# A change to a kernel

A Trainium2 kernel in raw Bass. Each change is traced through the code before it is run; then its result is given, and at the end why.

## The inputs

From the reference program:

~~~python
D_MODEL = 2048
BATCH = 1
SEQ = 256
DEPTH = 2
D_CONV = 512
D_HGRN = 768
D_RET = 768
D_MIX = D_CONV + D_HGRN + D_RET
CONV_WIDTH = 31
HGRN_HEAD_DIM = 128
HGRN_HEADS = D_HGRN // HGRN_HEAD_DIM
RET_HEAD_DIM = 128
RET_HEADS = D_RET // RET_HEAD_DIM
CHUNK = 64
D_FF = 4 * D_MODEL
ROPE_BASE = 10000.0
LN_EPS = 1e-5
DEEPNORM_ALPHA = (2.0 * DEPTH) ** 0.25
DEEPNORM_BETA = (8.0 * DEPTH) ** -0.25
SPLITS = (D_CONV, D_CONV,
          D_HGRN, D_HGRN, D_HGRN, D_HGRN,
          D_RET, D_RET, D_RET, D_RET)
D_IN = sum(SPLITS)
HEAD_DIM = 128
GRID_W = 64
NA_HEADS = 6
NA_WIN_H = 8
NA_WIN_W = 16
DN_HEADS = 6
DN_CONV = 5
DN_CHUNK = 64
MEM_HEADS = 4
MEM_LEN = 256
DIFF_HEADS = 6
DIFF_VDIM = 2 * HEAD_DIM
Q_BLOCK = 128
ROPE_THETA = 10000.0
EPS = 1e-6
N_EVEN = (DEPTH + 1) // 2
N_ODD = DEPTH // 2
NA_W = NA_HEADS * HEAD_DIM
DN_W = DN_HEADS * HEAD_DIM
MEM_W = MEM_HEADS * HEAD_DIM
DIFF_W = DIFF_HEADS * DIFF_VDIM
MIX_W = NA_W + DN_W + MEM_W
def setup_inputs(seed=0):
    out = dict(first_inputs(seed))
    for name, value in second_inputs(seed + 1).items():
        if name != "x":
            out[name + "_2"] = value
    return out
def setup_inputs(seed=0):
    import zlib
    import numpy as np
    out = dict(_drawn_inputs(seed))
    spreads = {}
    factors = {'b_dw': 5.812,
     'conv_ln_g': 8.0,
     'conv_ln_b': 8.0,
     'hgrn_lb': 8.0,
     'hgrn_norm_g': 8.0,
     'ret_gn_g': 8.0,
     'ret_gn_b': 8.0,
     'mem_norm_g_2': 8.0,
     'na_q_norm_2': 8.0,
     'na_k_norm_2': 8.0,
     'na_rpb_2': 8.0,
     'dn_dt_bias_2': 8.0,
     'dn_out_norm_2': 3.271,
     'e_mem_q_norm_2': 8.0,
     'e_mem_k_norm_2': 8.0,
     'df_q_norm_2': 7.211,
     'df_k_norm_2': 8.0,
     'df_subln_2': 12.714,
     'o_mem_q_norm_2': 8.0,
     'o_mem_k_norm_2': 8.0}
    for name, (base, spread) in spreads.items():
        noise = np.random.default_rng([zlib.crc32(name.encode()), seed]).standard_normal(out[name].shape)
        drawn = base * np.exp(spread * noise) if base else spread * noise
        out[name] = __import__('jax').numpy.asarray(drawn.astype(out[name].dtype))
    for name, factor in factors.items():
        out[name] = (out[name] * factor).astype(out[name].dtype)
    return out
~~~

## The kernel

This version passes the check below. Parts that the changes do not touch are left out, as marked.

~~~python
import math
import numpy as np
import concourse.bass as bass
from concourse import mybir
F32 = mybir.dt.float32
F32R = mybir.dt.float32r
I32 = mybir.dt.int32
ACT = mybir.ActivationFunctionType
ALU = mybir.AluOpType
AX_X = mybir.AxisListType.X
P = 128
SEQ = 256
TT = SEQ // P
D = 2048
KT = D // P
NC = 512
D_FF = 8192
DEPTH = 2
HEADS = 6
HD = 128
HALF = HD // 2
HW = HEADS * HD
CONV_C = 512
CONV_W = 31
D_IN = 2 * CONV_C + 8 * HW
LN_EPS = 1e-5
EPS = 1e-6
ALPHA = (2.0 * DEPTH) ** 0.25
BLOCKS = 8
KB = KT // BLOCKS
AHEAD = 6
class Count:
    def __init__(self, sem, made=0):
        self.sem = sem
        self.made = self.first = made
        self.seen = {}
    def up(self, n=1):
        self.made += n
        return self.sem, n
    def now(self):
        return self.sem, self.made
    def next(self, who, n=1):
        self.seen[who] = self.seen.get(who, self.first) + n
        return self.sem, self.seen[who]
# ... lines 45 to 58 left out
def constants():
# ... lines 60 to 68 left out
    c0 = np.clip(c - 8, 0, 48)
# ... lines 70 to 79 left out
def set_up(nc, dram, out):
# ... lines 81 to 98 left out
    k.a_hi = sb("a_hi", 80 * K, [P, KT, SEQ], F32R)
    k.a_lo = sb("a_lo", 96 * K, [P, KT, SEQ], F32R)
# ... lines 101 to 109 left out
    k.ident, k.tri, k.tri_t, k.ones = (k.square[:, n, :] for n in range(4))
    k.small, k.small_end = t0 + 2 * K, t0 + 4 * K
    k.stats = small("stats", [P, TT, D // NC, 6])
    k.mv = small("mv", [P, TT, 2])
    k.rstd = small("rstd", [P, TT])
    k.eps = small("eps", [P, 2])
# ... lines 116 to 123 left out
    k.gain = sb("gain", t0 + 5 * K, [P, D])
    k.shift = sb("shift", t0 + 13 * K, [P, D])
    k.t1 = t0 + 5 * K
    k.t2 = t0 + 21 * K
    k.ps_unit = nc.alloc_psum_tensor("ps_unit", [P, 2, TT, NC], F32)
    k.ps = nc.alloc_psum_tensor("ps_mix", [P, 4, NC], F32)
    def count(*names):
        return (Count(nc.alloc_semaphore(name)) for name in names)
# ... lines 132 to 135 left out
    k.count, k.later, k.taken_over = count, later, []
    k.raw_ready = [nc.alloc_semaphore(f"raw_ready{j}") for j in range(BLOCKS)]
    k.hi_ready = nc.alloc_semaphore("hi_ready")
    k.lo_ready = nc.alloc_semaphore("lo_ready")
    k.block_done = nc.alloc_semaphore("block_done")
    k.evacuated = nc.alloc_semaphore("evacuated")
    k.block0 = dict.fromkeys(("sp", "act", "dve", "pe", "pool"), 0)
# ... lines 143 to 146 left out
    k.stats_ready = nc.alloc_semaphore("stats_ready")
    k.stats_units = 0
    k.consts_in, k.row_in, k.eps_set, k.turn_source = count("consts_in", "row_in", "eps_set", "turn_source")
# ... lines 150 to 155 stand in the diff
    first = k.block0["sp"]
    k.block0["sp"] += units * BLOCKS
    with sp.Fori(0, units // 2) as i:
        for s in range(2):
            sp_unit(sp, k, weights, 0, i * (2 * BLOCKS) + first, s, i * (2 * NC) + (column + s * NC))
def sp_first_units(sp, k, x, weights):
    w = weights.rearrange("(kt p) n -> p kt n", p=P)
    for c in range(CONV_UNITS * BLOCKS):
        j, at = c % BLOCKS, c // BLOCKS * NC
        if c % 2 == 0 and c // 2 < D // NC:
            cols = slice(c // 2 * NC, (c // 2 + 1) * NC)
            sp.dma_start(k.x[:, :, cols], tokens(x)[:, :, cols]).then_inc(*k.x_in[c // 2].up(16))
        sp.wait_ge(k.block_done, c + 1)
        sp.dma_start(k.raw[:, j], w[:, KB * j:KB * (j + 1), at:at + NC]).then_inc(k.raw_ready[j], 16)
    k.block0["sp"] += CONV_UNITS * BLOCKS
def sp_unit(sp, k, weights, row, b0, s, column):
    w = weights[row:row + D, :].rearrange("(kt p) n -> p kt n", p=P)
    for j in range(BLOCKS):
        sp.wait_ge(k.block_done, b0 + (s * BLOCKS + j + 1))
        sp.dma_start(k.raw[:, j], w[:, KB * j:KB * (j + 1), bass.ds(column, NC)]).then_inc(k.raw_ready[j], 16)
def act_split(act, k, b0, c):
    j = c % BLOCKS
    act.wait_ge(k.raw_ready[j], b0 * 2 + 16 * (c // BLOCKS + 1))
    k.nc.scalar.activation(k.w_hi[:, j], k.raw[:, j], ACT.Copy).then_inc(k.hi_ready, 1)
def dve_split(dve, k, b0, c):
# ... lines 181 to 201 stand in the diff
    pairs = units // 2
    if tile:
        pe_turn_start(pe, k, tile)
        for c in range(2 * BLOCKS):
            if c < BLOCKS:
                pe_turn_step(pe, k, tile, c)
            pe_block(pe, k, first, c, k.a_hi, k.a_lo)
        first += 2 * BLOCKS
        pairs -= 1
    if pairs:
        with pe.Fori(0, pairs) as i:
            for c in range(2 * BLOCKS):
                pe_block(pe, k, i * (2 * BLOCKS) + first, c, k.a_hi, k.a_lo)
def split_units(eng, k, who, split, units, take=None, last=False):
    first = k.block0[who]
    k.block0[who] += units * BLOCKS
    pairs = units // 2
    def pair(b0, i, ending):
        for s in range(2):
            for c in range(AHEAD, AHEAD + BLOCKS):
                if take and c == AHEAD + BLOCKS - 1:
                    take(b0, s, i)
                if not (ending and s == 1 and c >= BLOCKS):
                    split(eng, k, b0, s * BLOCKS + c)
    loops = pairs - 1 if last else pairs
    if loops:
        with eng.Fori(0, loops) as i:
            pair(i * (2 * BLOCKS) + first, i, False)
    if last:
        pair(first + loops * 2 * BLOCKS, loops, True)
def no_blocks(n):
    pass
class Meanwhile:
    def __init__(self, eng, k, who, block, units, take=None):
        self.eng, self.k, self.block, self.take = eng, k, block, take
        self.ahead = 0 if who == "pe" else AHEAD
        self.first = k.block0[who]
        k.block0[who] += units * BLOCKS
        self.done, self.blocks = 0, units * BLOCKS
    def __call__(self, n):
        for _ in range(n):
# ... lines 243 to 254 left out
    def evacuated(self, units):
        return self.k.evacuated, 2 * BLOCKS + self.first + units * BLOCKS
def wait_unit(eng, k, b0, s):
    eng.wait_ge(k.block_done, b0 + (s + 2) * BLOCKS)
def act_take_proj(act, k, column=0):
    def take(b0, s, i):
        wait_unit(act, k, b0, s)
        k.nc.scalar.activation(k.proj[:, :, bass.ds(i * (2 * NC) + (column + s * NC), NC)], k.ps_unit[:, s],
                               ACT.Copy).then_inc(k.evacuated, BLOCKS)
    return take
def dve_take_residual(dve, k):
# ... lines 266 to 276 stand in the diff
    last.then_inc(k.stats_ready, 1)
def pe_turn_bank(pe, k, tile, g):
    pe.wait_ge(*k.turn_source.next("pe"))
    if g >= 4:
        pe.wait_ge(*k.turn_lo.next("pe bank"))
    bank = k.ps[:, g % 4, :].rearrange("p (a s) -> p a s", a=KB)
# ... lines 283 to 285 left out
    last.then_inc(*k.turned.up())
def pe_turn_start(pe, k, tile):
    for g in range(4):
        pe_turn_bank(pe, k, tile, g)
def pe_turn_step(pe, k, tile, j):
    for g in ((), (4,), (5,), (6, 7))[j] if j < 4 else ():
        pe_turn_bank(pe, k, tile, g)
    pe.wait_ge(*k.turn_lo.next("pe"))
    if j == BLOCKS - 1:
        k.turn_lo.next("pe bank", 4)
def pe_turn_end(pe, k):
    pe.wait_ge(*k.turn_lo.next("pe", BLOCKS))
    k.turn_lo.next("pe bank", 4)
def act_turn_bank(act, k, g):
    act.wait_ge(*k.turned.next("act"))
    k.nc.scalar.activation(k.a_hi[:, KB * g:KB * (g + 1), :],
                           k.ps[:, g % 4, :].rearrange("p (a s) -> p a s", a=KB), ACT.Copy).then_inc(*k.turn_hi.up())
def act_turn(act, k):
    for g in range(BLOCKS):
        act_turn_bank(act, k, g)
def dve_turn_bank(dve, k, g):
    dve.wait_ge(*k.turn_hi.next("dve"))
    part = slice(KB * g, KB * (g + 1))
    k.nc.vector.tensor_tensor(k.a_lo[:, part, :], k.ps[:, g % 4, :].rearrange("p (a s) -> p a s", a=KB),
                              k.a_hi[:, part, :].bitcast(F32), ALU.subtract).then_inc(*k.turn_lo.up())
def dve_turn_behind(dve, k):
    def after(chunk):
        banks = range(2 * chunk - 2, 2 * chunk) if chunk else ()
        for g in (*banks, *((6, 7) if chunk == D // NC - 1 else ())):
            dve_turn_bank(dve, k, g)
    return after
# ... lines 317 to 319 left out
def pool_rows(pool, k, *rows):
    for row, to in zip(rows, (k.gain, k.shift)):
        pool.dma_start(to[:], row.partition_broadcast(P)).then_inc(*k.row_in.up(16))
def no_step(chunk):
    pass
def dve_layer_norm(dve, k, units, done, run=no_blocks, after=no_step):
    v = k.nc.vector
    k.stats_units += units
    dve.wait_ge(k.stats_ready, k.stats_units)
    for t in range(TT):
        last = v.bn_aggr(k.mv[:, t, :], k.stats[:, t].rearrange("p c s -> p (c s)"))
    last.then_inc(*k.aggregated.up())
    run(2)
    dve.wait_ge(*k.root.next("dve"))
    v.reciprocal(k.rstd[:], k.rstd[:]).then_inc(*k.dve_step.up())
    dve.wait_ge(*k.row_in.next("dve", 32))
    dve.wait_ge(*k.dve_step.now())
    for c in range(D // NC):
        cols = slice(c * NC, (c + 1) * NC)
# ... lines 339 to 350 left out
def act_sqrt_table(k):
    k.nc.scalar.activation(k.warm[:], k.eps[:, 0:1], ACT.Sqrt)
def act_layer_norm(act, k):
# ... lines 354 to 363 stand in the diff
    first = k.block0["sp"]
    k.block0["sp"] += FF_GROUPS * FF_UNITS * BLOCKS
    w2_groups = w2.rearrange("(q kt p) n -> p q kt n", kt=KT, p=P)
    w1_rows = w1.rearrange("(kt p) n -> p kt n", p=P)
    with sp.Fori(0, FF_GROUPS) as q:
        b0 = q * (FF_UNITS * BLOCKS) + first
        for u in range(FF_UNITS):
            for j in range(BLOCKS):
                rows = slice(KB * j, KB * (j + 1))
                if u < 4:
                    src = w1_rows[:, rows, bass.ds(q * D + u * NC, NC)]
                else:
# ... lines 376 to 382 stand in the diff
    def turn(n, u):
        pe.wait_ge(k.relu2_ready, n + (u + 3))
        pe.wait_ge(k.f_lo_ready, n + (u + 1))
        for kt in range(4):
            bank = k.ps[:, 2 * (u % 2) + kt // 2, :].rearrange("p (a s) -> p a s", a=2)
            for t in range(TT):
                last = k.nc.tensor.transpose(bank[:, kt % 2, t * P:(t + 1) * P],
                                             k.relu2[:, u % 2, t, kt * P:(kt + 1) * P], k.ident)
        last.then_inc(k.f_turned, 1)
    def group(q, g0, between=None):
        b0 = q * (FF_UNITS * BLOCKS) + (first + g0 * FF_UNITS * BLOCKS)
# ... lines 394 to 399 stand in the diff
                if j == 4 and 1 <= u <= 4:
                    turn(n, u - 1)
                if u == 4 and j == 6:
                    pe.wait_ge(k.f_lo_ready, n + 6)
# ... lines 404 to 423 stand in the diff
            for j in range(AHEAD, AHEAD + 4):
                act_split(act, k, b0, u * BLOCKS + j)
                if between:
                    between(u, j - AHEAD)
            if 1 <= u <= 4:
# ... lines 429 to 434 stand in the diff
                    between(u, j - AHEAD)
            if u < 4:
# ... lines 437 to 446 stand in the diff
    done = layer * FF_GROUPS * 4
    with pool.Fori(0, FF_GROUPS) as q:
        b0 = q * (FF_UNITS * BLOCKS) + first
        n = q * 4 + done
        for u in range(4):
            pool.wait_ge(k.evacuated, b0 + (u + 3) * BLOCKS)
# ... lines 453 to 463 stand in the diff
            for j in range(AHEAD, AHEAD + 4):
                dve_split(dve, k, b0, u * BLOCKS + j)
                if between:
                    between(u, j - AHEAD)
            if 1 <= u <= 4:
                dve.wait_ge(k.f_hi_ready, n + u)
# ... lines 470 to 485 stand in the diff
LEVELS = 7
# ... lines 487 to 491 left out
def first_mix_tile(k):
    def tile(kt, t):
        at = P * kt if kt < 4 else HQ + P * (kt - 4) if kt < 10 else RQ + P * (kt - 10)
        return k.proj[:, t, at:at + P]
    return tile
def first_buffers(k):
# ... lines 498 to 533 left out
    count = k.count
# ... lines 535 to 569 left out
        last = v.tensor_scalar(k.cos[:, t, :], k.inv_freq[:], k.pos_f[:, t:t + 1], None, ALU.mult)
# ... lines 571 to 575 left out
    first, second = 6.28125, 2029 / 2.0 ** 20
    for part in (first, second, 2 * math.pi - first - second):
# ... lines 578 to 601 left out
    for t, first, end in ((0, 0, 4), (1, 4, LEVELS)):
# ... lines 603 to 622 left out
        last = k.nc.tensor.transpose(k.ps[:, 0, c * 32:(c + 1) * 32], k.conv_rows[:, c * P:(c + 1) * P],
                                     k.ident[0:CONV_W + 1, 0:CONV_W + 1])
# ... lines 625 to 672 left out
        last = v.bn_aggr(k.conv_mv[:, t, :], k.conv_stats[:, t, :])
# ... lines 674 to 685 left out
        last = v.scalar_tensor_tensor(y, y, k.conv_rstd[:, t:t + 1], k.conv_shift[:], ALU.mult, ALU.add)
# ... lines 687 to 906 left out
        last = v.tensor_tensor(yt, yt, k.h_ms[:, t * HEADS:(t + 1) * HEADS].unsqueeze(2).to_broadcast([P, HEADS, HD]),
                               ALU.mult)
# ... lines 909 to 930 left out
        last = g.tensor_tensor(x2, x2, w1, ALU.add)
# ... lines 932 to 1025 left out
        last = v.bn_stats(k.r_stats[:, n, :], o[:, n, :])
    step(last)
    for n in range(TT * HEADS):
        last = v.bn_aggr(k.r_mv[:, n, :], k.r_stats[:, n, :])
# ... lines 1030 to 1055 left out
MW = MEM_HEADS * HD
# ... lines 1057 to 1063 left out
DIFF_W = DIFF_MAPS * HD
# ... lines 1065 to 1069 left out
OQ, OK, OV, OG = (n * DIFF_W for n in range(4))
# ... lines 1071 to 1076 left out
    k.normed_x = k.sb("normed_x", k.p0, [P, TT, D])
# ... lines 1078 to 1084 left out
    k.ss = small("ss", [P, TT, 2])
# ... lines 1086 to 1147 left out
    count, later = k.count, k.later
# ... lines 1149 to 1156 left out
    k.square_sum, k.rms_root, k.gw_hi_ready, k.gw_lo_ready, k.gates_done = \
# ... lines 1158 to 1192 left out
        last = k.nc.scalar.activation(junk[:, t, :], src[:, t, :], ACT.Square, accum_out=k.ss[:, t, 0:1])
# ... lines 1194 to 1197 left out
def dve_mean_square(dve, k, units):
    v = k.nc.vector
    k.stats_units += units
    dve.wait_ge(k.stats_ready, k.stats_units)
    for t in range(TT):
        last = v.bn_aggr(k.mv[:, t, :], k.stats[:, t].rearrange("p c s -> p (c s)"))
    last.then_inc(*k.dve_step.up())
    dve.wait_ge(*k.dve_step.now())
    v.tensor_tensor(k.ss[:, :, 0], k.mv[:, :, 0], k.mv[:, :, 0], ALU.mult).then_inc(*k.dve_step.up())
    dve.wait_ge(*k.dve_step.now())
    v.tensor_tensor(k.ss[:, :, 0], k.ss[:, :, 0], k.mv[:, :, 1], ALU.add).then_inc(*k.aggregated.up())
def act_root_mean_square(act, k):
    act_sqrt_table(k)
    act.wait_ge(*k.aggregated.next("act"))
    k.nc.scalar.activation(k.ss[:, :, 1], k.ss[:, :, 0], ACT.Sqrt, bias=k.eps[:, 1:2]).then_inc(*k.rms_root.up())
def dve_rms(dve, k, src, dst, gain, run=no_blocks, after=no_step):
    v = k.nc.vector
    dve.wait_ge(*k.rms_root.next("dve"))
    v.reciprocal(k.ss[:, :, 1], k.ss[:, :, 1]).then_inc(*k.dve_step.up())
    dve.wait_ge(*k.dve_step.now())
    for c in range(D // NC):
        cols = slice(c * NC, (c + 1) * NC)
        for t in range(TT):
            last = v.scalar_tensor_tensor(dst[:, t, cols], src[:, t, cols], k.ss[:, t, 1:2], gain[:, cols],
                                          ALU.mult, ALU.mult)
        last.then_inc(*k.turn_source.up(2))
        run(1)
        after(c)
# ... lines 1226 to 1232 left out
        cols = slice(c * NC, (c + 1) * NC)
# ... lines 1234 to 1256 left out
def act_memory(act, k):
    def between(u, j):
        if (u, j) == (3, 2):
            act.wait_ge(*k.aggregated.next("act"))
            k.nc.scalar.activation(k.mem_root[:], k.mem_root[:], ACT.Sqrt, bias=k.eps[:, 1:2]).then_inc(*k.root.up())
        elif u == 5:
            act_turn_bank(act, k, j)
    return between
def pe_memory(pe, k):
    def tile(kt, t):
        return k.mem[:, t, kt * P:(kt + 1) * P]
    def between(u, j):
        if u == 5:
            pe_turn_bank(pe, k, tile, j)
    return between
# ... lines 1272 to 1277 left out
        last = k.nc.tensor.matmul(out, k.gw_hi[:, kt, :], k.a_lo[:, kt, :], start=False, stop=kt == KT - 1)
# ... lines 1279 to 1282 left out
        last = k.nc.tensor.transpose(k.ps[:, t, 0:DN_GATES], k.gate_rows[:, t * P:(t + 1) * P],
                                     k.ident[0:DN_GATES, 0:DN_GATES])
# ... lines 1285 to 1312 left out
    _, att_e, att_t = arrays
# ... lines 1314 to 1377 left out
    att_s, _, _ = arrays
    def output(n):
        _, _, _, _, gate, out = maps[n]
# ... lines 1381 to 1403 left out
    last = bias[:, :, :, GRID - 1:]
    return bass.AP(last.tensor, last.offset, [list(step) for step in last.ap[:-1]] + [[-1, GRID]])
# ... lines 1406 to 1455 left out
    part = k.head_ss[:, :, first:first + n]
    k.nc.scalar.activation(part, part, ACT.Sqrt, scale=1.0 / HD, bias=k.eps[:, 1:2]).then_inc(*k.heads_rooted.up())
def dve_divide(dve, k, first, n):
    dve.wait_ge(*k.heads_rooted.next("dve"))
    part = k.head_ss[:, :, first:first + n]
# ... lines 1461 to 1487 left out
    for part in range(3):
# ... lines 1489 to 1508 left out
        last = a.activation(k.dn_sq[:, t, :], k.proj[:, t, DQ:DQ + 2 * HW], ACT.Square)
# ... lines 1510 to 1532 left out
        last = tensor.transpose(k.ps[:, 3, c * DN_TAPS:(c + 1) * DN_TAPS], k.dn_rows[:, c * P:(c + 1) * P],
                                k.ident[0:DN_TAPS, 0:DN_TAPS])
# ... lines 1535 to 1547 left out
    for part in range(3):
# ... lines 1549 to 1597 left out
    for part in range(3):
# ... lines 1599 to 1624 left out
        last = v.tensor_reduce(k.head_ss[:, t, 0:DIRS], k.dn_sq[:, t, :].rearrange("p (n e) -> p n e", n=DIRS), AX_X, ALU.add)
# ... lines 1626 to 1631 left out
        last = scale_heads(k, k.proj, DQ, DIRS, 0, t)
# ... lines 1633 to 1637 left out
        last = v.tensor_scalar(k.att_gain[:, n:n + 1], k.att_gain[:, n:n + 1], k.att_gain[:, n + 1:n + 2], HD ** -0.5,
                               ALU.mult, ALU.mult)
# ... lines 1640 to 1642 left out
    bias = k.na_bias[:].rearrange("p h t r c -> p (h t r) c")
# ... lines 1644 to 1650 left out
        last = scale_heads(k, k.proj, MQ, MEM_HEADS, E_MQ, t)
# ... lines 1652 to 1660 left out
    for first, n, src in even_sources(k):
# ... lines 1662 to 1676 left out
    for first, n, src in even_sources(k):
# ... lines 1678 to 1722 left out
    for t, first, end in ((0, 0, 4), (1, 4, LEVELS)):
# ... lines 1724 to 1727 left out
        last = g.tensor_tensor(gate, gate, k.dn_norm[:].unsqueeze(1).to_broadcast([P, HEADS, HD]), ALU.mult)
# ... lines 1729 to 1811 left out
    def group(count, kept, g, left, right, turn=False):
        nonlocal banks
        if readers[banks % 4]:
            pe.wait_ge(*readers[banks % 4])
        out = bank_of(k, banks)
        for x in range(4):
            n = 4 * g + x
            if turn:
                last = tensor.transpose(out[:, x, :], left[:, n, :], k.ident)
            else:
                last = tensor.matmul(out[:, x, :], left[:, n, :], right[:, n, :], start=True, stop=True)
        last.then_inc(*count.up())
        readers[banks % 4] = kept.next("issued")
        banks += 1
# ... lines 1826 to 1880 left out
        last = v.tensor_scalar(k.dn_outside[:, d, :], tri, -1.0, 1e30, ALU.add, ALU.mult)
# ... lines 1882 to 1924 left out
    def by_token(to, scale, tile, out=out):
# ... lines 1926 to 1937 left out
        last = v.scalar_tensor_tensor(k.dn_r[:, n, :], out[:, n, :], k.dn_ecum[:, 1 - d, n:n + 1],
                                      k.proj[:, 1 - d, DV + h * HD:DV + (h + 1) * HD], ALU.mult, ALU.subtract)
# ... lines 1940 to 1951 left out
        last = v.tensor_reduce(k.dn_ms[:, t, :], k.dn_a[:, t, dirs(1), :], AX_X, ALU.add)
# ... lines 1953 to 1962 left out
def even_mix_tile(k):
    def tile(kt, t):
        at = NQ + P * kt if kt < HEADS else DG + P * (kt - HEADS) if kt < 2 * HEADS else MQ + P * (kt - 2 * HEADS)
        return k.proj[:, t, at:at + P]
    return tile
# ... lines 1968 to 1985 left out
def rotate_in_place(own, k, which, at, step, tiles=range(TT), run=no_blocks):
# ... lines 1987 to 1998 left out
        last = own.tensor_tensor(x2, x2, w1, ALU.add)
# ... lines 2000 to 2009 left out
    rotate_in_place(k.nc.gpsimd, k, 1, OK, step, tiles=(1,)).then_inc(*k.o_keys.up())
# ... lines 2011 to 2013 left out
        bank = (k.o_turn_kept.made - k.o_turn_kept.first) % 4
# ... lines 2015 to 2077 left out
        cols = k.proj[:, :, OG + h * 2 * HD:OG + (h + 2) * 2 * HD]
# ... lines 2079 to 2140 left out
def dve_odd_attention(dve, k, run):
# ... lines 2142 to 2149 left out
    for which in range(2):
        for n, (x, part) in enumerate(((0, 0), (1, 1), (1, 0), (0, 1))):
            gain = k.o_gain[:, which, part * HALF:(part + 1) * HALF].unsqueeze(1).to_broadcast([P, TT, HALF])
# ... lines 2153 to 2162 left out
        last = scale_heads(k, k.proj, MQ, MEM_HEADS, SS_MQ, t)
# ... lines 2164 to 2166 left out
        last = v.tensor_tensor(mem_q, mem_q, k.o_mem_gain[:].unsqueeze(1).to_broadcast([P, MEM_HEADS, HD]), ALU.mult)
# ... lines 2168 to 2185 left out
    rotate_in_place(v, k, 1, OK, step, tiles=(0,), run=run).then_inc(*k.o_keys.up())
# ... lines 2187 to 2217 left out
    for h in range(HEADS):
        if h % 2 == 0:
            dve.wait_ge(*k.o_gate_done.next("dve"))
        cols = slice(h * 2 * HD, (h + 1) * 2 * HD)
# ... lines 2222 to 2226 left out
    def tile(kt, t):
        at = OV + P * kt if kt < DIFF_MAPS else MG + P * (kt - DIFF_MAPS)
        return k.proj[:, t, at:at + P]
    return tile
CONV_UNITS = 2 * CONV_C // NC
IN_UNITS, OUT_UNITS, MEM_UNITS = D_IN // NC, D // NC, 4 * MW // NC
ODD_UNITS = 4 * DIFF_W // NC
# ... lines 2234 to 2236 left out
def x_tile(k):
    return lambda kt, t: k.x[:, t, kt * P:(kt + 1) * P]
def rows_tile(buffer):
    return lambda kt, t: buffer[:, t, kt * P:(kt + 1) * P]
def tokens(ap):
    return ap.rearrange("(t p) d -> p t d", p=P)
def two_blocks_kernel(nc, dram, out):
# ... lines 2244 to 2247 left out
    with nc.Block() as block:
        @block.sync
        def _(sp):
# ... lines 2251 to 2269 left out
            for c in range(OUT_UNITS):
                sp.wait_ge(k.stats_ready, FIRST_SUMS + OUT_UNITS + c + 1)
                cols = slice(c * NC, (c + 1) * NC)
                sp.dma_start(tokens(k.out[0])[:, :, cols], k.x[:, :, cols]).then_inc(*k.stored.up(16))
            sp.wait_ge(*k.stored.now())
        @block.gpsimd
        def _(pool):
            pool.sem_inc(k.relu2_ready, 2)
            nc.gpsimd.memset(k.eps[:, 0:1], LN_EPS)
            nc.gpsimd.memset(k.eps[:, 1:2], EPS).then_inc(*k.eps_set.up())
# ... lines 2280 to 2282 left out
            for l in range(DEPTH):
                if l:
                    pool.wait_ge(*k.turned.next("pool", BLOCKS))
                pool_first_rows(pool, k, l)
                pool_hgrn(pool, k)
                pool_retention(pool, k, l)
# ... lines 2289 to 2294 stand in the diff
                    pool.dma_start(k.mem_gain[:], d["mem_norm_g_2"].partition_broadcast(P)).then_inc(*k.mem_in.up(16))
                k.block0["pool"] += (IN_UNITS + OUT_UNITS) * BLOCKS
# ... lines 2297 to 2302 left out
            pool.wait_ge(*k.turned.next("pool", 2 * BLOCKS))
            pool_even_rows(pool, k)
            pool_delta(pool, k)
            pool.wait_ge(*k.turned.next("pool", BLOCKS))
            pool_rows(pool, k, d["o_ln_g_2"][0])
            pool.wait_ge(*k.turned.next("pool", BLOCKS))
# ... lines 2309 to 2311 left out
        def _(act):
            for c in range(AHEAD):
                act_split(act, k, 0, c)
                act_turn_bank(act, k, c)
            for g in range(AHEAD, BLOCKS):
# ... lines 2317 to 2324 stand in the diff
                if l == 0:
                    act_positions(act, k)
# ... lines 2327 to 2338 stand in the diff
            run(10)
            act.wait_ge(*k.normed.next("act", BLOCKS))
# ... lines 2341 to 2346 left out
            run = Meanwhile(act, k, "act", act_split, IN_UNITS - DELTA_UNITS, act_take_columns(act, k, EVEN_COLUMNS))
            act_even_inputs(act, k, run)
# ... lines 2349 to 2357 stand in the diff
            split_units(act, k, "act", act_split, OUT_UNITS, last=True)
        @block.vector
        def _(dve):
            dve.sem_inc(k.evacuated, 2 * BLOCKS)
            dve.sem_inc(k.f_lo_ready, 2)
            dve.wait_ge(*k.consts_in.next("dve", 16))
            for g in range(BLOCKS):
                if g % 2 == 0:
                    dve.wait_ge(*k.x_in[g // 2].next("dve", 16))
                    dve.sem_inc(*k.turn_source.up(2))
                if g < AHEAD:
# ... lines 2369 to 2375 stand in the diff
                    dve_positions(dve, k)
                dve_conv(dve, k, l, run)
# ... lines 2378 to 2389 stand in the diff
            dve.wait_ge(*k.row_in.next("dve", 16))
            dve_rms(dve, k, k.x, k.normed_x, k.gain, run)
# ... lines 2392 to 2396 left out
            dve_gate_rows(dve, k)
            dve_even_inputs(dve, k, Meanwhile(dve, k, "dve", dve_split, IN_UNITS - DELTA_UNITS))
# ... lines 2399 to 2408 stand in the diff
            split_units(dve, k, "dve", dve_split, OUT_UNITS, dve_take_residual(dve, k), last=True)
        @block.tensor
        def _(pe):
            pe.sem_inc(k.block_done, BLOCKS)
# ... lines 2413 to 2425 stand in the diff
            pe_gate_columns(pe, k)
# ... lines 2427 to 2434 stand in the diff
        assert old.made == made, old.sem
INPUTS = ("x", "positions", "w_in", "w_dw", "b_dw", "conv_ln_g", "conv_ln_b", "hgrn_lb", "hgrn_norm_g", "ret_gn_g", "ret_gn_b",
# ... lines 2437 to 2453 left out
~~~

## The check

Each version is built for the chip and then run in the instruction-level simulator with its race detector on. The run must end, and the outputs must be finite and agree with the reference within bounds. A version can fail by a data race, a semaphore race, a deadlock, NaN or inf, wrong values, a read of memory that it has not written, or a refusal by the build. The simulator fills memory that was never written with NaN and refuses most reads of bytes that still belong to an earlier tile.

## Change 1, to the kernel above

~~~diff
--- before.py
+++ after.py
@@ -150,6 +150,7 @@
     k.x_in = [Count(nc.alloc_semaphore(f"x_in{c}")) for c in range(D // NC)]
     k.turned, k.turn_hi, k.turn_lo, k.pos_in, k.angles = count("turned", "turn_hi", "turn_lo", "pos_in", "angles")
     k.rotary, k.aggregated, k.root, k.normed, k.dve_step = count("rotary", "aggregated", "root", "normed", "dve_step")
+    k.tile_done, k.x_scaled = count("tile_done", "x_scaled")
     k.act_step, k.pool_step, k.stored = count("act_step", "pool_step", "stored")
     return k
 def sp_units(sp, k, weights, units, column=0):
@@ -181,21 +182,213 @@
     j = c % BLOCKS
     dve.wait_ge(k.hi_ready, b0 + (c + 1))
     k.nc.vector.tensor_tensor(k.w_lo[:, j], k.raw[:, j], k.w_hi[:, j].bitcast(F32), ALU.subtract).then_inc(k.lo_ready, 1)
-def pe_block(pe, k, b0, c, hi, lo):
+def pe_block(pe, k, b0, c, hi, lo, tiles=range(TT)):
     s, j = c // BLOCKS % 2, c % BLOCKS
-    if j == 0:
-        pe.wait_ge(k.evacuated, b0 + (c + BLOCKS))
-    pe.wait_ge(k.lo_ready, b0 + (c + 1))
+    if 0 in tiles:
+        if j == 0:
+            pe.wait_ge(k.evacuated, b0 + (c + BLOCKS))
+        pe.wait_ge(k.lo_ready, b0 + (c + 1))
     for n in range(KB):
         kt = KB * j + n
-        for t in range(TT):
+        for t in tiles:
             tokens = slice(t * P, (t + 1) * P)
             acc = k.ps_unit[:, s, t, :]
             w_hi, w_lo = k.w_hi[:, j, n, :], k.w_lo[:, j, n, :]
             k.nc.tensor.matmul(acc, hi[:, kt, tokens], w_hi, start=kt == 0, stop=False)
             k.nc.tensor.matmul(acc, hi[:, kt, tokens], w_lo, start=False, stop=False)
             last = k.nc.tensor.matmul(acc, lo[:, kt, tokens], w_hi, start=False, stop=kt == KT - 1)
-    last.then_inc(k.block_done, 1)
+    if TT - 1 in tiles:
+        last.then_inc(k.block_done, 1)
+    return last
+SEAM = BLOCKS // 2
+SEAM_BANKS = ((0, 0), (0, 1), (1, 0), (1, 1), (0, 2), (1, 2), (0, 3), (1, 3))
+def seam_bank(k, n):
+    t, c = SEAM_BANKS[n]
+    part = slice(4 * c, 4 * c + 4), slice(t * P, (t + 1) * P)
+    return k.ps[:, n % 4, :].rearrange("p (a s) -> p a s", a=4), k.a_hi[:, part[0], part[1]], k.a_lo[:, part[0], part[1]]
+def pe_seam_bank(pe, k, tile, n):
+    t, c = SEAM_BANKS[n]
+    pe.wait_ge(*k.turn_source.next("pe"))
+    if n >= 4:
+        pe.wait_ge(*k.turn_lo.next("pe bank"))
+    for x in range(4):
+        last = k.nc.tensor.transpose(k.ps[:, n % 4, x * P:(x + 1) * P], tile(4 * c + x, t), k.ident)
+    last.then_inc(*k.turned.up())
+def pe_seam_last(pe, k, b0, u, hi, lo, tile):
+    c0 = u * BLOCKS
+    for j in range(SEAM):
+        pe_block(pe, k, b0, c0 + j, hi, lo)
+    for j in range(SEAM, BLOCKS):
+        last = pe_block(pe, k, b0, c0 + j, hi, lo, (0,))
+    last.then_inc(*k.tile_done.up())
+    for j in range(SEAM, BLOCKS):
+        pe_block(pe, k, b0, c0 + j, hi, lo, (1,))
+        if j == BLOCKS - 2:
+            pe_seam_bank(pe, k, tile, 0)
+    pe_seam_bank(pe, k, tile, 1)
+def pe_seam_first(pe, k, b0, tile):
+    for t in range(TT):
+        for j in range(SEAM):
+            if j % 2 == 0:
+                pe.wait_ge(*k.turn_lo.next("pe"))
+            pe_block(pe, k, b0, j, k.a_hi, k.a_lo, (t,))
+            if (t, j) in ((0, 2), (0, 3), (1, 1), (1, 2)):
+                pe_seam_bank(pe, k, tile, {(0, 2): 2, (0, 3): 3, (1, 1): 4, (1, 2): 5}[t, j])
+    for j in range(SEAM, BLOCKS):
+        if j % 2 == 0:
+            pe.wait_ge(*k.turn_lo.next("pe", TT))
+        pe_block(pe, k, b0, j, k.a_hi, k.a_lo)
+        if j == SEAM:
+            for n in (6, 7):
+                pe_seam_bank(pe, k, tile, n)
+    k.turn_lo.next("pe bank", 4)
+def act_seam_bank(act, k, n):
+    bank, hi, _ = seam_bank(k, n)
+    act.wait_ge(*k.turned.next("act"))
+    k.nc.scalar.activation(hi, bank, ACT.Copy).then_inc(*k.turn_hi.up())
+def act_seam(act, k, b0, c0, root):
+    act_sqrt_table(k)
+    act_split(act, k, b0, c0 + SEAM - 1)
+    for t in range(TT):
+        root(t)
+        for n in (2 * t, 2 * t + 1):
+            act_seam_bank(act, k, n)
+    for c in (SEAM, SEAM + 1):
+        act_split(act, k, b0, c0 + c)
+    for n in range(4, 8):
+        act_seam_bank(act, k, n)
+def dve_seam_bank(dve, k, n):
+    bank, hi, lo = seam_bank(k, n)
+    dve.wait_ge(*k.turn_hi.next("dve"))
+    k.nc.vector.tensor_tensor(lo, bank, hi.bitcast(F32), ALU.subtract).then_inc(*k.turn_lo.up())
+def dve_seam(dve, k, b0, u, chunk, norm):
+    c0 = (u + 1) * BLOCKS
+    def statistics(t):
+        cols = slice(chunk * NC, (chunk + 1) * NC)
+        x = k.x[:, t, cols]
+        if t == 0:
+            dve.wait_ge(*k.tile_done.next("dve"))
+        else:
+            wait_unit(dve, k, b0, u)
+        ins = add_residual(k, x, k.ps_unit[:, u % 2, t], norm.scale)
+        if t == 0:
+            ins.then_inc(*k.dve_step.up())
+            dve.wait_ge(*k.dve_step.now())
+        else:
+            ins.then_inc(k.evacuated, BLOCKS)
+            dve.wait_ge(k.evacuated, b0 + (u + 3) * BLOCKS)
+        ins = k.nc.vector.bn_stats(k.stats[:, t, chunk, :], x)
+        if t == 0:
+            ins.then_inc(*k.dve_step.up())
+            dve.wait_ge(k.stats_ready, k.stats_units - 1)
+            dve.wait_ge(*k.dve_step.now())
+        else:
+            ins.then_inc(k.stats_ready, 1)
+            dve.wait_ge(k.stats_ready, k.stats_units)
+        norm.aggregate(dve, k, t)
+    statistics(0)
+    norm.columns(dve, k, 0, (0, 1))
+    dve_seam_bank(dve, k, 0)
+    statistics(1)
+    dve_seam_bank(dve, k, 1)
+    dve_split(dve, k, b0, c0 + SEAM - 1)
+    norm.columns(dve, k, 1, (0, 1))
+    dve_seam_bank(dve, k, 2)
+    dve_seam_bank(dve, k, 3)
+    for c in (2, 3):
+        norm.columns(dve, k, None, (c,))
+        dve_split(dve, k, b0, c0 + SEAM + c - 2)
+        for t in range(TT):
+            dve_seam_bank(dve, k, 2 * c + t)
+class LayerNorm:
+    def __init__(self, scale):
+        self.scale = scale
+    def aggregate(self, dve, k, t):
+        k.nc.vector.bn_aggr(k.mv[:, t, :], k.stats[:, t].rearrange("p c s -> p (c s)")).then_inc(*k.aggregated.up())
+    def columns(self, dve, k, tile, chunks):
+        v = k.nc.vector
+        tiles = range(TT) if tile is None else (tile,)
+        if tile == 0:
+            dve.wait_ge(*k.row_in.next("dve", 32))
+        dve.wait_ge(*k.aggregated.now())
+        parts = [(t, slice(c * NC, (c + 1) * NC)) for c in chunks for t in tiles]
+        for t, cols in parts:
+            last = v.scalar_tensor_tensor(k.x[:, t, cols], k.x[:, t, cols], k.mv[:, t, 0:1], k.gain[:, cols],
+                                          ALU.subtract, ALU.mult)
+        last.then_inc(*k.dve_step.up())
+        if tile is not None:
+            dve.wait_ge(*k.root.next("dve"))
+            v.reciprocal(k.rstd[:, tile:tile + 1], k.rstd[:, tile:tile + 1]).then_inc(*k.dve_step.up())
+        dve.wait_ge(*k.dve_step.now())
+        for t, cols in parts:
+            v.scalar_tensor_tensor(k.x[:, t, cols], k.x[:, t, cols], k.rstd[:, t:t + 1], k.shift[:, cols],
+                                   ALU.mult, ALU.add).then_inc(*k.turn_source.up())
+class RootMeanSquare:
+    scale = None
+    def aggregate(self, dve, k, t):
+        v = k.nc.vector
+        mean, variance, mean_square = k.mv[:, t, 0:1], k.mv[:, t, 1:2], k.ss[:, t, 0:1]
+        v.bn_aggr(k.mv[:, t, :], k.stats[:, t].rearrange("p c s -> p (c s)")).then_inc(*k.dve_step.up())
+        dve.wait_ge(*k.dve_step.now())
+        v.scalar_tensor_tensor(mean_square, mean, mean, variance, ALU.mult, ALU.add).then_inc(*k.aggregated.up())
+    def columns(self, dve, k, tile, chunks):
+        v = k.nc.vector
+        tiles = range(TT) if tile is None else (tile,)
+        if tile is not None:
+            if tile == 0:
+                dve.wait_ge(*k.row_in.next("dve", 16))
+            dve.wait_ge(*k.rms_root.next("dve"))
+            v.reciprocal(k.ss[:, tile, 1:2], k.ss[:, tile, 1:2]).then_inc(*k.dve_step.up())
+            dve.wait_ge(*k.dve_step.now())
+        for c in chunks:
+            cols = slice(c * NC, (c + 1) * NC)
+            for t in tiles:
+                v.scalar_tensor_tensor(k.normed_x[:, t, cols], k.x[:, t, cols], k.ss[:, t, 1:2], k.gain[:, cols],
+                                       ALU.mult, ALU.mult).then_inc(*k.turn_source.up())
+def act_ln_root(act, k):
+    def root(t):
+        act.wait_ge(*k.aggregated.next("act"))
+        k.nc.scalar.activation(k.rstd[:, t:t + 1], k.mv[:, t, 1:2], ACT.Sqrt, bias=k.eps[:, 0:1]).then_inc(*k.root.up())
+    return root
+def act_rms_root(act, k):
+    def root(t):
+        act.wait_ge(*k.aggregated.next("act"))
+        k.nc.scalar.activation(k.ss[:, t, 1:2], k.ss[:, t, 0:1], ACT.Sqrt, bias=k.eps[:, 1:2]).then_inc(*k.rms_root.up())
+    return root
+def pe_out_units(pe, k, mixed, tile):
+    first = k.block0["pe"]
+    k.block0["pe"] += OUT_UNITS * BLOCKS
+    pe_turn_start(pe, k, mixed)
+    for c in range((OUT_UNITS - 1) * BLOCKS):
+        if c < BLOCKS:
+            pe_turn_step(pe, k, mixed, c)
+        pe_block(pe, k, first, c, k.a_hi, k.a_lo)
+    pe_seam_last(pe, k, first, OUT_UNITS - 1, k.a_hi, k.a_lo, tile)
+def pe_pair_after_seam(pe, k, tile):
+    first = k.block0["pe"]
+    k.block0["pe"] += 2 * BLOCKS
+    pe_seam_first(pe, k, first, tile)
+    for c in range(BLOCKS, 2 * BLOCKS):
+        pe_block(pe, k, first, c, k.a_hi, k.a_lo)
+def act_out_units(act, k, root):
+    first = k.block0["act"]
+    k.block0["act"] += OUT_UNITS * BLOCKS
+    for c in range(AHEAD, OUT_UNITS * BLOCKS + SEAM - 1):
+        act_split(act, k, first, c)
+    act_seam(act, k, first, OUT_UNITS * BLOCKS, root)
+def dve_out_units(dve, k, norm):
+    first = k.block0["dve"]
+    k.block0["dve"] += OUT_UNITS * BLOCKS
+    k.stats_units += OUT_UNITS
+    for u in range(OUT_UNITS - 1):
+        for c in range(AHEAD, AHEAD + BLOCKS):
+            if c == AHEAD + BLOCKS - 1:
+                residual(dve, k, first, u, u, norm.scale)
+            dve_split(dve, k, first, u * BLOCKS + c)
+    last = OUT_UNITS - 1
+    for c in range(AHEAD, BLOCKS + SEAM - 1):
+        dve_split(dve, k, first, last * BLOCKS + c)
+    dve_seam(dve, k, first, last, last, norm)
 def pe_units(pe, k, units, tile=None):
     first = k.block0["pe"]
     k.block0["pe"] += units * BLOCKS
@@ -266,11 +459,14 @@
     def take(b0, s, i):
         residual(dve, k, b0, s, i * 2 + s)
     return take
-def residual(dve, k, b0, u, chunk):
+def add_residual(k, x, out, scale=None):
+    if scale is None:
+        return k.nc.vector.tensor_tensor(x, x, out, ALU.add)
+    return k.nc.vector.scalar_tensor_tensor(x, x, scale, out, ALU.mult, ALU.add)
+def residual(dve, k, b0, u, chunk, scale=None):
     wait_unit(dve, k, b0, u)
     cols = bass.ds(chunk * NC, NC)
-    k.nc.vector.tensor_tensor(k.x[:, :, cols], k.x[:, :, cols], k.ps_unit[:, u % 2],
-                              ALU.add).then_inc(k.evacuated, BLOCKS)
+    add_residual(k, k.x[:, :, cols], k.ps_unit[:, u % 2], scale).then_inc(k.evacuated, BLOCKS)
     dve.wait_ge(k.evacuated, b0 + (u + 3) * BLOCKS)
     for t in range(TT):
         last = k.nc.vector.bn_stats(k.stats[:, t, bass.ds(chunk, 1), :].rearrange("p c s -> p (c s)"), k.x[:, t, cols])
@@ -354,10 +550,8 @@
     act_sqrt_table(k)
     act.wait_ge(*k.aggregated.next("act"))
     k.nc.scalar.activation(k.rstd[:], k.mv[:, :, 1], ACT.Sqrt, bias=k.eps[:, 0:1]).then_inc(*k.root.up())
-def dve_scale_residual(dve, k):
-    dve.wait_ge(*k.turn_lo.now())
-    k.nc.vector.tensor_scalar(k.x[:], k.x[:], ALPHA, None, ALU.mult).then_inc(*k.dve_step.up())
-    dve.wait_ge(*k.dve_step.now())
+def pool_scale_residual(pool, k):
+    k.nc.gpsimd.tensor_scalar(k.x[:], k.x[:], ALPHA, None, ALU.mult).then_inc(*k.x_scaled.up())
 FF_GROUPS = D_FF // D
 FF_UNITS = 2 * (D // NC)
 def sp_feed_forward(sp, k, w1, w2):
@@ -376,7 +570,7 @@
                     src = w2_groups[:, bass.ds(q, 1), rows, (u - 4) * NC:(u - 3) * NC].rearrange("p q kt n -> p (q kt) n")
                 sp.wait_ge(k.block_done, b0 + (u * BLOCKS + j + 1))
                 sp.dma_start(k.raw[:, j], src).then_inc(k.raw_ready[j], 16)
-def pe_feed_forward(pe, k, layer, tile, between=None):
+def pe_feed_forward(pe, k, layer, tile, between=None, after=None):
     first = k.block0["pe"]
     k.block0["pe"] += FF_GROUPS * FF_UNITS * BLOCKS
     done = layer * FF_GROUPS * 4
@@ -394,6 +588,12 @@
         n = q * 4 + (done + g0 * 4)
         for u in range(FF_UNITS):
             hi, lo = (k.a_hi, k.a_lo) if u < 4 else (k.f_hi, k.f_lo)
+            if g0 == 0 and u == 0:
+                pe_seam_first(pe, k, b0, tile)
+                continue
+            if after and g0 == FF_GROUPS - 1 and u == FF_UNITS - 1:
+                pe_seam_last(pe, k, b0, u, hi, lo, after)
+                continue
             for j in range(BLOCKS):
                 if u == 4 and j == 0:
                     pe.wait_ge(k.f_lo_ready, n + 5)
@@ -404,20 +604,16 @@
                 if between:
                     between(u, j)
                 pe_block(pe, k, b0, u * BLOCKS + j, hi, lo)
-    def turn_step(u, j):
-        if u == 0:
-            pe_turn_step(pe, k, tile, j)
-    pe_turn_start(pe, k, tile)
-    group(0, 0, turn_step)
+    group(0, 0)
     for q in range(1, FF_GROUPS):
         group(0, q, between if q == FF_GROUPS - 1 else None)
 def turned_unit(k, u):
     return k.ps[:, 2 * (u % 2):2 * (u % 2) + 2, :].rearrange("p b (a s) -> p (b a) s", a=2)
-def act_feed_forward(act, k, layer, between=None):
+def act_feed_forward(act, k, layer, between=None, root=None):
     first = k.block0["act"]
     k.block0["act"] += FF_GROUPS * FF_UNITS * BLOCKS
     done = layer * FF_GROUPS * 4
-    def group(q, between=None):
+    def group(q, between=None, root=None):
         b0 = q * (FF_UNITS * BLOCKS) + first
         n = q * 4 + done
         for u in range(FF_UNITS):
@@ -429,6 +625,10 @@
                 act.wait_ge(k.f_turned, n + (u + 2))
                 k.nc.scalar.activation(k.f_hi[:, 4 * (u - 1):4 * u, :], turned_unit(k, u - 1),
                                        ACT.Copy).then_inc(k.f_hi_ready, 1)
+            if root and u == FF_UNITS - 1:
+                act_split(act, k, b0, u * BLOCKS + AHEAD + 4)
+                act_seam(act, k, b0, FF_UNITS * BLOCKS, root)
+                continue
             for j in range(AHEAD + 4, AHEAD + 8):
                 act_split(act, k, b0, u * BLOCKS + j)
                 if between:
@@ -437,10 +637,9 @@
                 wait_unit(act, k, b0, u)
                 act.wait_ge(k.relu2_ready, n + (u + 1))
                 k.nc.scalar.activation(k.relu[:, u % 2], k.ps_unit[:, u % 2], ACT.Relu).then_inc(k.evacuated, BLOCKS)
-    with act.Fori(0, FF_GROUPS - 1 if between else FF_GROUPS) as q:
+    with act.Fori(0, FF_GROUPS - 1) as q:
         group(q)
-    if between:
-        group(FF_GROUPS - 1, between)
+    group(FF_GROUPS - 1, between, root)
 def pool_feed_forward(pool, k, layer):
     first = k.block0["pool"]
     k.block0["pool"] += FF_GROUPS * FF_UNITS * BLOCKS
@@ -453,11 +652,14 @@
             pool.wait_ge(k.f_turned, n + (u + 1))
             k.nc.gpsimd.tensor_tensor(k.relu2[:, u % 2], k.relu[:, u % 2], k.relu[:, u % 2],
                                       ALU.mult).then_inc(k.relu2_ready, 1)
-def dve_feed_forward(dve, k, layer, between=None):
+def dve_feed_forward(dve, k, layer, between=None, norm=None):
     first = k.block0["dve"]
     k.block0["dve"] += FF_GROUPS * FF_UNITS * BLOCKS
     done = layer * FF_GROUPS * 4
-    def group(q, between=None):
+    scaled = k.x_scaled.next("dve")
+    if norm:
+        k.stats_units += FF_GROUPS * OUT_UNITS
+    def group(q, between=None, norm=None):
         b0 = q * (FF_UNITS * BLOCKS) + first
         n = q * 4 + done
         for u in range(FF_UNITS):
@@ -470,16 +672,21 @@
                 part = slice(4 * (u - 1), 4 * u)
                 k.nc.vector.tensor_tensor(k.f_lo[:, part, :], turned_unit(k, u - 1), k.f_hi[:, part, :].bitcast(F32),
                                           ALU.subtract).then_inc(k.f_lo_ready, 1)
+            if norm and u == FF_UNITS - 1:
+                dve_split(dve, k, b0, u * BLOCKS + AHEAD + 4)
+                dve_seam(dve, k, b0, u, u - 4, norm)
+                continue
             for j in range(AHEAD + 4, AHEAD + 8):
                 if u >= 4 and j == AHEAD + 7:
+                    if u == 4:
+                        dve.wait_ge(*scaled)
                     residual(dve, k, b0, u, u - 4)
                 dve_split(dve, k, b0, u * BLOCKS + j)
                 if between:
                     between(u, j - AHEAD)
-    with dve.Fori(0, FF_GROUPS - 1 if between else FF_GROUPS) as q:
+    with dve.Fori(0, FF_GROUPS - 1) as q:
         group(q)
-    if between:
-        group(FF_GROUPS - 1, between)
+    group(FF_GROUPS - 1, between, norm)
 CA, CG = 0, CONV_C
 HQ, HF, HI, HG = (2 * CONV_C + n * HW for n in range(4))
 RQ, RK, RV, RG = (2 * CONV_C + (4 + n) * HW for n in range(4))
@@ -2289,6 +2496,7 @@
                 pool.wait_ge(*k.turned.next("pool", BLOCKS if l else 2 * BLOCKS))
                 pool_rows(pool, k, d["ln1_g"][l], d["ln1_b"][l])
                 pool.wait_ge(*k.turned.next("pool", BLOCKS))
+                pool_scale_residual(pool, k)
                 pool_rows(pool, k, d["ln2_g"][l], d["ln2_b"][l])
                 if l == DEPTH - 1:
                     pool.dma_start(k.mem[:], tokens(d["mem_2"][0])).then_inc(*k.mem_in.up(16))
@@ -2317,8 +2525,6 @@
                 act_turn_bank(act, k, g)
             act.wait_ge(*k.eps_set.next("act"))
             for l in range(DEPTH):
-                if l:
-                    act_turn(act, k)
                 split_units(act, k, "act", act_split, CONV_UNITS, act_take_proj(act, k))
                 run = Meanwhile(act, k, "act", act_split, IN_UNITS - CONV_UNITS, act_take_proj(act, k, HQ))
                 act_conv(act, k, l, run)
@@ -2327,12 +2533,11 @@
                 act_hgrn(act, k, l, run)
                 act_retention(act, k, l, run)
                 act_turn(act, k)
-                split_units(act, k, "act", act_split, OUT_UNITS)
-                act_layer_norm(act, k)
-                act_turn(act, k)
-                act_feed_forward(act, k, l, act_memory(act, k) if l == DEPTH - 1 else None)
+                act_out_units(act, k, act_ln_root(act, k))
                 if l < DEPTH - 1:
-                    act_layer_norm(act, k)
+                    act_feed_forward(act, k, l, root=act_ln_root(act, k))
+                else:
+                    act_feed_forward(act, k, l, between=act_memory(act, k))
             run = Meanwhile(act, k, "act", act_split, MEM_UNITS, act_take_memory(act, k))
             run(1)
             act_layer_norm(act, k)
@@ -2349,9 +2554,7 @@
             act_even_attention(act, k)
             act_delta(act, k)
             act_turn(act, k)
-            split_units(act, k, "act", act_split, OUT_UNITS)
-            act_root_mean_square(act, k)
-            act_turn(act, k)
+            act_out_units(act, k, act_rms_root(act, k))
             split_units(act, k, "act", act_split, IN_UNITS - ODD_UNITS, act_take_proj(act, k, MQ))
             act_odd_attention(act, k, Meanwhile(act, k, "act", act_split, ODD_UNITS, act_take_proj(act, k)))
             act_turn(act, k)
@@ -2369,7 +2572,6 @@
                     dve_split(dve, k, 0, g)
                 dve_turn_bank(dve, k, g)
             for l in range(DEPTH):
-                dve_scale_residual(dve, k)
                 split_units(dve, k, "dve", dve_split, CONV_UNITS)
                 run = Meanwhile(dve, k, "dve", dve_split, IN_UNITS - CONV_UNITS)
                 if l == 0:
@@ -2378,12 +2580,11 @@
                 dve_hgrn(dve, k, l, run)
                 dve_retention(dve, k, l, run)
                 dve_turn(dve, k)
-                split_units(dve, k, "dve", dve_split, OUT_UNITS, dve_take_residual(dve, k))
-                dve_layer_norm(dve, k, OUT_UNITS, k.turn_source, after=dve_turn_behind(dve, k))
-                dve_scale_residual(dve, k)
-                dve_feed_forward(dve, k, l, dve_memory(dve, k) if l == DEPTH - 1 else None)
+                dve_out_units(dve, k, LayerNorm(ALPHA))
                 if l < DEPTH - 1:
-                    dve_layer_norm(dve, k, FF_GROUPS * OUT_UNITS, k.turn_source, after=dve_turn_behind(dve, k))
+                    dve_feed_forward(dve, k, l, norm=LayerNorm(None))
+                else:
+                    dve_feed_forward(dve, k, l, between=dve_memory(dve, k))
             run = Meanwhile(dve, k, "dve", dve_split, MEM_UNITS)
             dve_layer_norm(dve, k, FF_GROUPS * OUT_UNITS, k.normed, run)
             run(14 - run.done)
@@ -2399,10 +2600,7 @@
             dve_even_attention(dve, k)
             dve_delta(dve, k)
             dve_turn(dve, k)
-            split_units(dve, k, "dve", dve_split, OUT_UNITS, dve_take_residual(dve, k))
-            dve.wait_ge(*k.row_in.next("dve", 16))
-            dve_mean_square(dve, k, OUT_UNITS)
-            dve_rms(dve, k, k.x, k.normed_x, k.gain, after=dve_turn_behind(dve, k))
+            dve_out_units(dve, k, RootMeanSquare())
             split_units(dve, k, "dve", dve_split, IN_UNITS - ODD_UNITS)
             dve_odd_attention(dve, k, Meanwhile(dve, k, "dve", dve_split, ODD_UNITS))
             dve_turn(dve, k)
@@ -2413,13 +2611,19 @@
             pe.sem_inc(k.f_turned, 2)
             pe.wait_ge(*k.consts_in.next("pe", 16))
             for l in range(DEPTH):
-                pe_units(pe, k, CONV_UNITS, x_tile(k))
+                if l == 0:
+                    pe_units(pe, k, CONV_UNITS, x_tile(k))
+                else:
+                    pe_pair_after_seam(pe, k, x_tile(k))
                 run = Meanwhile(pe, k, "pe", pe_block, IN_UNITS - CONV_UNITS)
                 pe_conv(pe, k, l, run)
                 pe_hgrn(pe, k, l, run)
                 pe_retention(pe, k, l, run)
-                pe_units(pe, k, OUT_UNITS, first_mix_tile(k))
-                pe_feed_forward(pe, k, l, x_tile(k), pe_memory(pe, k) if l == DEPTH - 1 else None)
+                pe_out_units(pe, k, first_mix_tile(k), x_tile(k))
+                if l < DEPTH - 1:
+                    pe_feed_forward(pe, k, l, x_tile(k), after=x_tile(k))
+                else:
+                    pe_feed_forward(pe, k, l, x_tile(k), between=pe_memory(pe, k))
             pe_turn_end(pe, k)
             pe_units(pe, k, MEM_UNITS)
             pe_units(pe, k, DELTA_UNITS, rows_tile(k.normed_x))
@@ -2427,8 +2631,8 @@
             pe_even_inputs(pe, k, Meanwhile(pe, k, "pe", pe_block, IN_UNITS - DELTA_UNITS))
             pe_even_attention(pe, k)
             pe_delta(pe, k)
-            pe_units(pe, k, OUT_UNITS, even_mix_tile(k))
-            pe_units(pe, k, IN_UNITS - ODD_UNITS, rows_tile(k.normed_x))
+            pe_out_units(pe, k, even_mix_tile(k), rows_tile(k.normed_x))
+            pe_pair_after_seam(pe, k, rows_tile(k.normed_x))
             pe_odd_attention(pe, k, Meanwhile(pe, k, "pe", pe_block, ODD_UNITS))
             pe_units(pe, k, OUT_UNITS, odd_mix_tile(k))
     for old, made in k.taken_over:
~~~

### Trace

1. Hunks in order.
 - set_up: adds counts `tile_done`, `x_scaled`.
 - `pe_block`: gains `tiles`; waits only with tile 0, `block_done` only with tile 1.
 - Seam functions: `k.ps` banks n%4, `a_hi`/`a_lo`, `turn_source`, `turned`, `turn_hi`, `turn_lo`.
 - `LayerNorm`/`RootMeanSquare`: x, `normed_x`, `mv`, `rstd`, `ss`, `aggregated`, `root`, `rms_root`.
 - Out-unit drivers for PE, ACT, DVE.
 - `residual`: optional scale.
 - `dve_scale_residual` is replaced by `pool_scale_residual`.
 - Feed-forward functions: the first unit enters through the seam, and the last may leave through it.
 - Engine bodies: calls swapped, `act_turn` and `dve_turn_behind` calls dropped.

2. `pe_block` halves. In `pe_seam_last`, blocks 0..3 run both tiles, 4..7 run tile 0, then 4..7 run tile 1. `block_done` rises once per block, with tile 1. Can SP overwrite weights between the halves? SP refills `raw[j]` only after `block_done`, and ACT rewrites `w_hi[j]` only after `raw_ready[j]`. Both halves are finished then, since the Trainium skill's TensorE page says matmuls complete in program order.

3. Split numbering. In `dve_out_units` the last unit splits relative c = 6..10, that is the unit's blocks 6, 7 and the next unit's 0, 1, 2. The seam then splits c0+3, c0+4, c0+5. The next section starts at AHEAD = 6, so nothing is skipped or repeated. ACT: the range ends at 4*8+3-1 = 34, relative 0..2 of the next unit; the seam adds 3, 4, 5. FF: u=7 splits 62..65, then 66, then 67..69 with c0=64. The same tally.

4. Does the seam deadlock? PE finishes tile 0 and raises `tile_done`; blocks 4..7 already have their `lo_ready`. DVE does `statistics(0)` and `aggregate(0)`. ACT, after split c0+3 (its raw is free once block 3 is done), runs `root(0)`. DVE `columns(0,(0,1))` raises `turn_source` by 2. PE bank 0 (after block 6) and bank 1 (after block 7) need 1 and 2. ACT copies banks 0 and 1. DVE needs bank 0, then `wait_unit`, which PE reaches after bank 0. `aggregate(1)` feeds `root(1)`. No back wait so far.

5. Continuing in `pe_seam_first`: t=0 j=0 needs `turn_lo` 1, j=2 needs 2, then bank 2 needs `turn_source` 3. DVE gives 3 and 4 from `columns(1,(0,1))`, after bank 1 and split c0+3, both available. t=1 needs `turn_lo` 3 and 4: DVE banks 2, 3. Bank 4, after (1,1), needs `turn_source` 5 and `turn_lo` 1; `columns(None,(2,))` supplies 5 and 6. Split c0+4 needs ACT's split, issued after ACT bank 3. j=4 needs `turn_lo` 6; banks 6, 7 need `turn_source` 7, 8, from chunk 3. Block 5 needs split c0+5, which DVE places before banks 6, 7. j=6 needs 8. No cycle.

6. Count totals. "pe" of `turn_lo`: 2+2+2+2 = 8. "pe bank": four waits plus `next("pe bank", 4)` = 8. `turned`, `turn_hi`, `turn_source`: 8 each, as an ordinary turn, so pool's `turned` waits stay aligned.

7. Is `a_hi` overwritten while the last out unit still reads it? ACT bank 0 writes kt 0..3, tokens 0..127. Tile 1 blocks read tokens 128..255 only. Tile 1's copy begins with bank 2, whose transposes follow all tile 1 matmuls on PE. DVE's `a_lo` writes wait on `turn_hi`. This holds.

8. PSUM banks. `ps_unit` is [P,2,2,512] fp32, so each (s,t) is one 2 KiB bank; DVE reading (1,0) while PE writes (1,1) touches different banks, which the PSUM page allows. `k.ps` bank 0 at entry: in out units, all eight `turn_lo` were awaited in unit 0; in FF, the wait `n + 6` on `f_lo_ready` at u=4 j=6 covers the f banks. Banks 4..7 wait for `turn_lo` 1..4 before reuse. Clean.

9. Bank order against data: `SEAM_BANKS` gives (0,2),(1,2) as 4, 5 and (0,3),(1,3) as 6, 7. `columns(None,(2,))` increments in order t=0, t=1. `tile(4c+x,t)` lands in column x*128, matching kt 4c+x. Values agree.

10. DVE read-after-write on its own queue, which the VectorE page says needs a wait. Residual to `bn_stats`: `dve_step` for t=0, `evacuated` for t=1. With s chunks before it, `stats_ready` at `stats_units - 1` (three for OUT) then `dve_step`; t=1 waits for the full count. `bn_aggr` to columns: `aggregated.now()`. First product to second: `dve_step.now()`, raised also by the reciprocal. RMS: `bn_aggr`, wait, mean*mean+variance, then `aggregated`; ACT roots it. Every hop has its wait.

11. `evacuated` values: 16 at the start, +8 per unit, so after unit u it is b0+8(u+3), the awaited value. Could ACT's FF unit 0 increment arrive first? That unit cannot finish without `turn_lo` from DVE seam banks issued after `statistics(1)`. Closed.

12. Scaling. The mixer residual becomes ALPHA*x+out with one PSUM input, legal for VectorE. The FF residual relies on pool: it waits for the eight ln1 transposes (`turned`), which imply all DVE x writes, scales x in SBUF, raises `x_scaled`. DVE waits `scaled` at u=4 before its first x access. `scaled` is taken once per layer: 1 then 2. Even and final residuals pass no scale, as previously. The removed `turn_lo` wait guarded x reads by PE; `turned` and later `block_done` waits cover those.

13. Gain and shift: `row_in` 32 or 16 is consumed once per norm, at tile 0; ln2 rows load after ln1's eighth `turned`, after DVE's last gain read. `normed_x` is written during the last even out unit; its printed possible sharer, proj, was transposed in unit 0. The address map is left out, so other sharers cannot be judged.

14. Left out: the `taken_over` list and the semaphore total; two semaphores are added, and counts of `root`, `aggregated`, `dve_step` change. Nothing printed shows them taken over.

15. Weighing: every chain followed closes. The riskiest new access is ACT's rewriting of `a_hi` during the last out unit, closed by PE order behind `pe_seam_bank` and `turned`; next is pool's write of x, closed by `turned` and `x_scaled`. The forecast is a pass, with residual doubt on the unseen assertion.

Verdict before the run: it passes the check (chance of passing: 80 in 100).

### Result

The version passed the check. It also gave the right result on a Trainium2 chip.

## Why change 1 passed

A near version deadlocked:

~~~text
DeadlockException: Deadlock detected!
simulate(): machine quiescent with 43 timeline(s) still parked — deadlock:
  core 0 I-13105: parked on SemWait { wait: SyncWait { sync_type: semaphore, id: 109, ant_name: Some("lo_ready"), wait_mode: sem_ge_imm, wait_value: Some(190), wait_reg: None }, receive_overhead_ns: 29 }
  core 0 I-131
~~~

From that version to this one:

~~~diff
--- before.py
+++ after.py
@@ -657,4 +657,5 @@
     k.block0["dve"] += FF_GROUPS * FF_UNITS * BLOCKS
     done = layer * FF_GROUPS * 4
+    scaled = k.x_scaled.next("dve")
     if norm:
         k.stats_units += FF_GROUPS * OUT_UNITS
@@ -679,5 +680,5 @@
                 if u >= 4 and j == AHEAD + 7:
                     if u == 4:
-                        dve.wait_ge(*k.x_scaled.now())
+                        dve.wait_ge(*scaled)
                     residual(dve, k, b0, u, u - 4)
                 dve_split(dve, k, b0, u * BLOCKS + j)
@@ -2581,5 +2582,4 @@
                 dve_turn(dve, k)
                 dve_out_units(dve, k, LayerNorm(ALPHA))
-                k.x_scaled.up()
                 if l < DEPTH - 1:
                     dve_feed_forward(dve, k, l, norm=LayerNorm(None))
~~~

`pool_scale_residual` multiplies `k.x` by `ALPHA` on Pool while VectorE will add the feed-forward output to it. Vector's wait must name the right Pool increment although the Python counter has already run ahead. The `gpsimd` body stands before the `vector` body, so both layers' `then_inc(*k.x_scaled.up())` have already been counted: `made` is 2 when Vector's code is built. `k.x_scaled.next("dve")` ignores `made` and counts Vector's own takes: 1 for layer 0, 2 for layer 1. It stands outside `group`, so the loop body and the last group share one value.

The near version raised `made` to 3 with the extra `k.x_scaled.up()`, attached to no instruction, and `now()` asked for 3. Pool increments only twice in the whole program, so Vector stops at the residual of layer 0, `u == 4`.

The message fits to the number. Mixer blocks before it are (14 + 4) * 8 = 144. At `j == AHEAD + 7` the next split is c = 4 * 8 + 13 = 45, so 144 + 45 = 189 splits are done. PE's block 45 waits for 144 + 46 = 190, the printed `lo_ready` value. The message prints that wait; that Vector is the one stuck on `x_scaled` is derived from the code. The deciding rule, that a wait's value must be reachable by increments, is the code's.

The trace in hindsight. The forecast was right. Step 12 decided it: "`scaled` is taken once per layer: 1 then 2" is what the near version lacked. It did not record that `made` is already 2 when Vector's body is built, which is why a `now()` there would fail. The split ranges of step 3, the `turn_lo` totals of steps 5 and 6 and the `evacuated` formula of step 11 all agree with the code. Steps 13 and 14 rested on left-out lines, the address map and the `taken_over` list; the pass settles that neither stopped this build or simulator run. The correct chip result was reported separately.

To carry over. When a counter is raised in one engine's body and waited on in another built later, check whether the wait takes the final total or the waiter's own running count, and compare it with the increments that can occur before that wait.
